# A change to a kernel

A Trainium2 kernel in Tile. Each change is traced through the code before it is run; then its result is given, and at the end why.

## The inputs

From the reference program:

~~~python
D_MODEL = 1024
BATCH = 1
SEQ = 512
DEPTH = 1
GRID_W = 64
CTX_LEN = 256
D_HYENA = 512
HYENA_ORDER = 2
FILTER_EMB = 33
FILTER_WIDTH = 64
FILTER_TARGET = 1e-2
FAST_DECAY_PCT = 0.3
SLOW_DECAY_PCT = 1.5
N_HEADS = 4
HEAD_DIM = 64
D_ATTN = N_HEADS * 2 * HEAD_DIM
ROPE_BASE = 10000.0
Q_BLOCK = 128
D_FF = ((8 * D_MODEL + 3 * 256 - 1) // (3 * 256)) * 256
EPS = 1e-6
OFF_Q = (HYENA_ORDER + 1) * D_HYENA
OFF_K = OFF_Q + D_ATTN
OFF_V = OFF_K + D_ATTN
OFF_G = OFF_V + D_ATTN
N_COLS = OFF_G + 2 * D_MODEL
DEPTH_2 = 2
N_MIXERS = 2
CHUNK = 128
GMLP_WIDTH = 2 * D_MODEL
GMLP_GROUPS = 8
GMLP_GROUP_DIM = GMLP_WIDTH // GMLP_GROUPS
FOX_HEAD_DIM = 64
FOX_HEADS = D_MODEL // FOX_HEAD_DIM
FOX_WIDTH = FOX_HEADS * FOX_HEAD_DIM
D_FF_2 = 4 * D_MODEL
N_GMLP = (DEPTH_2 + 1) // 2
N_FOX = DEPTH_2 // 2
RMS_EPS = 1e-6
LN_EPS = 1e-5
_drawn_inputs = setup_inputs
def setup_inputs(seed=0):
    out = dict(first_inputs(seed))
    for name, value in second_inputs(seed + 1).items():
        if name != "x":
            out[name + "_2"] = value
    return out
def setup_inputs(seed=0):
    import zlib
    import numpy as np
    out = dict(_drawn_inputs(seed))
    spreads = {}
    factors = {'g_mix_post': 2.955,
     'g_ffn_post': 3.081,
     'hy_conv_b': 8.0,
     'hy_f_b1': 3.416,
     'hy_f_b2': 2.826,
     'hy_f_freq': 8.0,
     'lambda_q1': 8.0,
     'lambda_k1': 8.0,
     'lambda_q2': 3.493,
     'att_subln_g': 4.174,
     'gmlp_ln_g_2': 7.426,
     'gmlp_ln_b_2': 7.322,
     'fox_q_g_2': 8.0,
     'fox_k_g_2': 8.0,
     'mix_norm_g_2': 3.221}
    for name, (base, spread) in spreads.items():
        noise = np.random.default_rng([zlib.crc32(name.encode()), seed]).standard_normal(out[name].shape)
        drawn = base * np.exp(spread * noise) if base else spread * noise
        out[name] = __import__('jax').numpy.asarray(drawn.astype(out[name].dtype))
    for name, factor in factors.items():
        out[name] = (out[name] * factor).astype(out[name].dtype)
    return out
~~~

## The kernel

This version passes the check below. Parts that the changes do not touch are left out, as marked.

~~~python
import math
from contextlib import ExitStack
import numpy as np
import concourse.bass as bass
import concourse.tile as tile
from concourse import mybir
F32 = mybir.dt.float32
F32R = mybir.dt.float32r
I32 = mybir.dt.int32
AF = mybir.ActivationFunctionType
ALU = mybir.AluOpType
AX = mybir.AxisListType
P = 128
T = 512
D = 1024
KD = D // P
LC = 256
NH = 4
FF = 2816
NFT = FF // P
FF2 = 4096
E2 = 2048
FH = 16
RT2 = math.sqrt(0.5)
V_BADA, V_GMIXPRE, V_GMIXPOST, V_GFFNPRE, V_GFFNPOST = 0, 48, 56, 64, 72
V_MIX2, V_MLP2 = 80, 96
V_CW, V_CB = 112, 148
V_SUBLN, V_LNG, V_LNB, V_QG, V_KG = 160, 161, 177, 193, 194
V_N = 195
def host_consts():
# ... lines 31 to 60 left out
    L = T
# ... lines 62 to 67 left out
    zc = z[idx].T
    deltas = np.abs(np.linspace(math.log(1e-2) / 1.5, math.log(1e-2) / 0.3, 512, dtype=f4))
    dec = np.exp((-t[:, None] * deltas[None, :]).astype(f4).astype(np.float64))
    decc = dec[idx]
    decc[L] = 0.0
    decc = decc.reshape(4, 2, P, 512).transpose(0, 2, 1, 3).reshape(4, P, 1024)
    half = 16
    inv = (f4(10000.0) ** (-np.arange(half, dtype=f4) / f4(half))).astype(f4)
    pos = np.arange(T)
    d = np.arange(P) % 64
# ... lines 78 to 88 left out
    return {
        "dft": dft.astype(f4), "zc": zc.astype(f4), "decay": decc.astype(f4), "rope": rope.astype(f4),
        "sel": sel.astype(f4),
        "bones": bones.astype(f4), "ident": np.eye(P, dtype=f4),
    }
def host_layout(inp):
    g = {k: np.asarray(v) for k, v in inp.items()}
    o = {}
    def col(v):
        return np.asarray(v).reshape(-1, P).T
    def wa(w):
        k, n = w.shape
        return w.reshape(k // P, P, n // P, P).transpose(2, 1, 0, 3).reshape(n // P, P, k)
    def wb(w):
        k, n = w.shape
        return w.reshape(k // 256, 2, P, n // 512, 512).transpose(3, 0, 2, 1, 4).reshape(n // 512, k // 256, P, 1024)
    def pair(a):
        n, _, k = a.shape
        return a.reshape(n // 2, 2, P, k).transpose(0, 2, 1, 3).reshape(n // 2, P, 2 * k)
    o["x"] = g["x"][0].reshape(4, P, D)
    o["ctx"] = g["ctx"][0].reshape(2, P, D)
    o["cc"] = np.stack([g["c"][0], g["c_ctx"]]).reshape(2, KD, P).transpose(2, 1, 0).reshape(P, 2 * KD)
    o["c_row"] = np.stack([g["c"][0], g["c_ctx"]])
# ... lines 112 to 155 left out
        o[f"w_m1_{i}"] = wa(g["mlp_w1_2"][i])
        o[f"w_m2_{i}"] = wa(g["mlp_w2_2"][i])
    o.update(host_consts())
    return {k: np.ascontiguousarray(v) for k, v in o.items()}
class VTile:
    def __init__(self, pool, shape, dtype, name):
        self.pool, self.shape, self.dtype, self.name = pool, tuple(shape), dtype, name
        self.writers, self.readers = [], []
        self.fin = 0.0
        self.real = None
class View:
    __slots__ = ("t", "ops", "part", "free")
    def __init__(self, t, ops=(), part=None, free=None):
        self.t, self.ops = t, ops
        self.part = part if part is not None else np.arange(t.shape[0])
        self.free = free if free is not None else np.arange(int(np.prod(t.shape[1:]))).reshape(t.shape[1:])
    @property
    def shape(self):
        return (len(self.part),) + self.free.shape
    def _with(self, op, part, free):
        return View(self.t, self.ops + (op,), part, free)
    def __getitem__(self, idx):
        i = idx if isinstance(idx, tuple) else (idx,)
        return self._with(("get", idx), self.part[i[0]], self.free[i[1:]] if i[1:] else self.free)
    def bitcast(self, dt):
        return self._with(("bitcast", dt), self.part, self.free)
    def unsqueeze(self, ax):
        return self._with(("unsqueeze", ax), self.part, np.expand_dims(self.free, ax - 1))
    def to_broadcast(self, shape):
        return self._with(("to_broadcast", shape), self.part, np.broadcast_to(self.free, tuple(shape[1:])))
    def rearrange(self, pat, **sizes):
        lhs, rhs = [x.split("(") for x in pat.split("->")]
        names = lhs[1].split(")")[0].split()
        head = lhs[0].split()
        assert len(head) == 1 and rhs[0].split()[0] == head[0]
        n = self.free.shape[0]
        known = int(np.prod([sizes[a] for a in names if a in sizes]))
        dims = [sizes[a] if a in sizes else n // known for a in names]
        out = rhs[0].split()[1:]
        return self._with(("rearrange", pat, sizes), self.part, self.free.reshape(dims).transpose([names.index(a) for a in out]))
    def resolve(self):
        ap = self.t.real
        for op in self.ops:
            if op[0] == "get":
                ap = ap[op[1]]
            elif op[0] == "rearrange":
                ap = ap.rearrange(op[1], **op[2])
            else:
                ap = getattr(ap, op[0])(op[1])
        return ap
    def region(self):
        if self.t.pool in PSUM_POOLS:
            return (0, P, int(self.free.min()) // T, int(self.free.max()) // T + 1)
        return (int(self.part[0]), int(self.part[-1]) + 1, int(self.free.min()), int(self.free.max()) + 1)
PSUM_POOLS = ("ps",)
def overlap(a, b):
    return a is None or b is None or (a[0] < b[1] and b[0] < a[1] and a[2] < b[3] and b[2] < a[3])
class Op:
    __slots__ = ("i", "eng", "call", "args", "kw", "preds", "succs", "cost", "allocs", "gate", "table", "start", "end", "npred", "ready", "lead", "bytes")
ACT_TABLE = {"Exp": "e", "Tanh": "e", "Ln": "l", "Silu": "s", "Sin": "s", "Gelu_apprx_tanh": "u"}
DMA_ENG = {"sync": "SP", "gpsimd": "POOL", "scalar": "ACT"}
class Recorder:
    def __init__(self):
        self.ops = []
        self.gate, self.lead = [], 8000.0
        for e in ("tensor", "vector", "scalar", "gpsimd", "sync"):
            setattr(self, e, RecEngine(self, e))
    def add(self, eng, call, args, kw):
        op = Op()
        op.i, op.call, op.args, op.kw = len(self.ops), call, args, kw
        op.eng = eng
        op.gate, op.lead, op.allocs = list(self.gate), self.lead, []
        outs, ins = [], []
        vs = [a for a in args if isinstance(a, View)]
        if "out" in kw:
            outs.append(kw["out"])
            ins += vs
        elif vs and vs[0] is args[0]:
            outs.append(vs[0])
            ins += vs[1:]
        else:
            ins += vs
        if call == "tensor_tensor_reduce":
            outs.append(ins.pop())
        if kw.get("accum_out") is not None:
            outs.append(kw["accum_out"])
        ins += [v for k, v in kw.items() if k not in ("out", "accum_out") and isinstance(v, View)]
        preds = set()
        for v in ins:
            t, r = v.t, v.region()
            preds.update(o for o, q in t.writers if overlap(q, r))
            assert t.writers, (t.name, call)
        for v in outs:
            t, r = v.t, v.region()
            preds.update(o for o, q in t.writers if overlap(q, r))
            preds.update(o for o, q in t.readers if overlap(q, r))
        for v in ins:
            v.t.readers.append((op.i, v.region()))
        for v in outs:
            t, r = v.t, v.region()
            if not t.writers:
                op.allocs.append(t)
            if r is not None:
                inside = lambda q: q is not None and r[0] <= q[0] and q[1] <= r[1] and r[2] <= q[2] and q[3] <= r[3]
                t.writers = [w for w in t.writers if not inside(w[1])]
                t.readers = [w for w in t.readers if not inside(w[1]) or w[0] == op.i]
            t.writers.append((op.i, r))
        preds.discard(op.i)
        op.preds = preds
        self.cost(op, outs, ins)
        self.ops.append(op)
        return op
    def cost(self, op, outs, ins):
        n = max([int(np.prod(v.shape[1:])) for v in ins] + [int(np.prod(v.shape[1:])) for v in outs])
        psum = any(v.t.pool in PSUM_POOLS for v in ins + outs)
        op.table, op.bytes = None, 0
        c = op.call
        if c == "dma_start":
            v = (outs + ins)[0]
            op.bytes = 4 * int(np.prod(v.shape))
            op.cost = 60.0 if op.eng == "SP" else 1000.0
        elif op.eng == "PE":
            n = int(np.prod(outs[0].shape[1:]))
            if c == "transpose":
                op.cost = 107.0
            else:
                wide = any(v.t.dtype == F32 and not any(o[0] == "bitcast" for o in v.ops) for v in ins)
                op.cost = max(107.0, n * (1.67 if wide else 0.4215))
        elif op.eng == "DVE":
            fast = c in ("tensor_copy", "tensor_scalar", "memset") and not psum
            op.cost = n * (0.521 if fast else 1.042) + 65.0
        elif op.eng == "ACT":
            op.cost = n * 0.833 + 93.0 + (93.0 if op.kw.get("accum_out") is not None else 0.0)
            extra = [a for a in op.args[2:] if isinstance(a, View)] + [v for k, v in op.kw.items() if k in ("scale", "bias") and isinstance(v, View)]
            op.cost += 93.0 * bool(extra) + 50.0 * (len(extra) > 1)
            f = op.args[2] if c == "activation" else None
            op.table = ACT_TABLE.get(f.name) if f is not None else None
        else:
            op.cost = (n * 165.0 + 300.0) if op.kw.get("op") == ALU.pow else n * 2.2 + 100.0
    def schedule(self, caps, ahead=4000, backlog=8000.0):
        import heapq
        ops = self.ops
        for o in ops:
            o.succs, o.npred, o.ready, o.start, o.end = [], len(o.preds), 0.0, None, None
        uses, span = {}, {}
        for o in ops:
            for v in self.views(o):
                span[v.t] = (span.get(v.t, (o.i,))[0], o.i)
        load = {p: np.zeros(len(ops) + 1, np.int32) for p in caps}
        for t, (a, b) in span.items():
            if t.pool in caps:
                load[t.pool][a:b + 1] += 1
        for p in caps:
            assert load[p].max() <= caps[p], (p, load[p].max(), caps[p], ops[int(load[p].argmax())].i)
        for o in ops:
            for p in o.preds:
                ops[p].succs.append(o.i)
            for t in {v.t for v in self.views(o)}:
                uses[t] = uses.get(t, 0) + 1
        free = dict(caps)
        engs = ("SP", "PE", "ACT", "DVE", "POOL")
        avail = {e: [] for e in engs}
        ready = {e: [] for e in engs}
        busy = {e: 0.0 for e in engs}
        table = None
        bw = 0.0
        events = []
        head = 0
        def push(o):
            heapq.heappush(avail[o.eng], (o.ready, o.i))
        for o in ops:
            if not o.npred:
                push(o)
        now = 0.0
        heapq.heappush(events, (0.0, 0, None))
        done = 0
        while done < len(ops):
            if not events:
                left = [o for o in ops if o.start is None][:5]
                raise RuntimeError(f"stuck at {now}: {[(o.i, o.eng, o.call, [t.name for t in o.allocs]) for o in left]} {free}")
            now = events[0][0]
            while events and events[0][0] <= now:
                _, _, ev = heapq.heappop(events)
                if ev is not None:
                    free[ev] += 1
            progress = True
            while progress:
                progress = False
                while head < len(ops) and ops[head].start is not None:
                    head += 1
                for e in engs:
                    if busy[e] > now:
                        continue
                    while avail[e] and avail[e][0][0] <= now:
                        heapq.heappush(ready[e], heapq.heappop(avail[e])[1])
                    pick, skipped, alt = None, [], None
                    while ready[e]:
                        i = heapq.heappop(ready[e])
                        o = ops[i]
                        if i - head > ahead:
                            skipped.append(i)
                            break
                        ok = True
                        need = {}
                        for t in o.allocs:
                            if t.pool in caps:
                                need[t.pool] = need.get(t.pool, 0) + 1
                        for p, k in need.items():
                            if free[p] < k or (i > head and load[p][head:i].max() + k > caps[p]):
                                ok = False
                        if ok and o.gate:
                            for g in o.gate:
                                if ops[g].start is None or ops[g].end > now + o.lead:
                                    ok = False
                                    if ops[g].start is not None:
                                        heapq.heappush(events, (ops[g].end - o.lead, -1, None))
                                    break
                        if ok and o.call == "dma_start" and bw > now + backlog:
                            ok = False
                            heapq.heappush(events, (bw - backlog, -1, None))
                        if ok and e == "ACT" and o.table and table and o.table != table and alt is None:
                            alt = i
                            continue
                        if ok and alt is not None and i - alt > 300:
                            skipped.append(i)
                            break
# ... lines 382 to 384 left out
                        skipped.append(i)
                        if len(skipped) > 60:
                            break
                    if pick is None and alt is not None:
                        pick, alt = alt, None
                    if alt is not None:
                        skipped.append(alt)
                    for s in skipped:
                        heapq.heappush(ready[e], s)
                    if pick is None:
                        if avail[e]:
                            heapq.heappush(events, (avail[e][0][0], -1, None))
                        continue
                    o = ops[pick]
                    progress = True
                    cost = o.cost
                    if e == "ACT" and o.table and o.table != table:
                        cost += 1283.0
                        table = o.table
                    o.start = now
                    busy[e] = now + cost
                    if o.call == "dma_start":
                        bw = max(bw, now + cost) + o.bytes / 330.0
                        o.end = bw + 2000.0
                    else:
                        o.end = now + cost
                    done += 1
                    heapq.heappush(events, (busy[e], -1, None))
                    for t in o.allocs:
                        if t.pool in caps:
                            free[t.pool] -= 1
                            load[t.pool][head:o.i] += 1
                    for t in {v.t for v in self.views(o)}:
                        uses[t] -= 1
                        t.fin = max(t.fin, o.end)
                        if not uses[t] and t.pool in caps:
                            load[t.pool][head:span[t][1] + 1] -= 1
                            heapq.heappush(events, (t.fin + 100.0, o.i, t.pool))
                    for s in o.succs:
                        q = ops[s]
                        lat = 0.0 if q.eng == o.eng == "PE" else (60.0 if q.eng == o.eng else 200.0)
                        q.ready = max(q.ready, o.end + lat)
                        q.npred -= 1
                        if not q.npred:
                            push(q)
                            heapq.heappush(events, (max(q.ready, now), -1, None))
        self.total = max(o.end for o in ops)
        return sorted(ops, key=lambda o: (o.start, o.i))
    @staticmethod
    def views(o):
        return [v for v in list(o.args) + list(o.kw.values()) if isinstance(v, View)]
    def issue(self, nc, order, pools):
        names = {"PE": nc.tensor, "DVE": nc.vector, "ACT": nc.scalar, "POOL": nc.gpsimd, "SP": nc.sync}
        for o in order:
            for v in self.views(o):
                t = v.t
                if t.real is None:
                    t.real = pools[t.pool](t)
            args = [a.resolve() if isinstance(a, View) else a for a in o.args]
            kw = {k: a.resolve() if isinstance(a, View) else a for k, a in o.kw.items()}
            getattr(names[o.eng], o.call)(*args, **kw)
class RecEngine:
    ENG = {"tensor": "PE", "vector": "DVE", "scalar": "ACT", "gpsimd": "POOL", "sync": "SP"}
    def __init__(self, rec, name):
        self._rec, self._eng = rec, self.ENG[name]
    def __getattr__(self, call):
        return lambda *a, **k: self._rec.add(self._eng, call, a, k)
class Builder:
    def __init__(self, ctx, tc, A, out, dbg=None):
        self.ctx, self.tc, self.A, self.out, self.dbg = ctx, tc, A, out, dbg or {}
        self.nc = tc.nc
        self.uid = 0
        self.bg = []
        self.ada_i, self.ada_on = 0, False
    def pump(self, n=1):
        for _ in range(n):
            if self.bg:
                self.bg.pop(0)()
                if self.ada_on and self.ada_i < 24:
                    self.ada_step()
    def nm(self, s):
        self.uid += 1
        return f"{s}_{self.uid}"
    def a(self, dt=F32, n=T):
        return View(VTile("a", [P, T], dt, self.nm("a")))
    def t(self, dt=F32):
        return View(VTile("t", [P, T], dt, self.nm("t")))
    def s(self, n, dt=F32):
        return View(VTile("s", [P, 32], dt, self.nm("s")))[:, :n]
    def w(self, pool, dt, name):
        return View(VTile(pool, [P, 1024], dt, name))
    def ps(self):
        return View(VTile("ps", [P, T], F32, self.nm("ps")))
    def dump(self, name, aps):
        if name in self.dbg:
            for dst, src in zip(self.dbg[name], aps):
                self.nc.gpsimd.dma_start(dst, src)
    def wload(self, src, after=()):
        nc = self.nc
        nc.gate = [w[0] for v in after for w in v.t.writers]
        n = src.shape[-1]
        raw = self.w("wr", F32, self.nm("wr"))
        hi = self.w("wh", F32R, self.nm("wh"))
        lo = self.w("wl", F32R, self.nm("wl"))
        nc.sync.dma_start(raw[:, :n], src)
        nc.gate = []
        nc.scalar.copy(hi[:, :n], raw[:, :n])
        nc.vector.tensor_tensor(lo[:, :n], raw[:, :n], hi[:, :n].bitcast(F32), op=ALU.subtract)
        return hi, lo
    def wkeep(self, src, after=()):
        nc = self.nc
        nc.gate = [w[0] for v in after for w in v.t.writers]
        raw = self.w("wr", F32, self.nm("wr"))
        nc.sync.dma_start(raw[:], src)
        nc.gate = []
        return [self.split(raw[:, e * T:(e + 1) * T]) for e in range(2)]
    def split(self, src, n=T, pool=None):
        nc = self.nc
        hi, lo = self.a(F32R), self.a(F32R)
        nc.scalar.copy(hi[:, :n], src)
        nc.vector.tensor_tensor(lo[:, :n], src, hi[:, :n].bitcast(F32), op=ALU.subtract)
        return hi, lo
# ... lines 507 to 519 left out
    def dup(self, x):
        out = []
        for i in range(2):
            d = self.a(F32R)
            for j in range(2):
                self.nc.gpsimd.dma_start(d[64 * j:64 * j + 64], x[64 * i:64 * i + 64])
            out.append(d)
        return out
    def mm3(self, ps, w, x, start, stop):
        mm = self.nc.tensor.matmul
        mm(ps, w[0], x[0], start=start, stop=False)
        mm(ps, w[0], x[1], start=False, stop=False)
        mm(ps, w[1], x[0], start=False, stop=stop)
    def lin(self, chunks, X, evac, extra=None):
        kt = sum(c[1] for c in chunks)
        ps = self.ps()
# ... lines 536 to 545 left out
    def tok_rms(self, xs, r):
        nc = self.nc
        m = self.s(3)
        for e in range(2):
            junk = self.t()
            nc.scalar.activation(junk[:], xs[e], AF.Square, scale=1.0 / 32, accum_out=m[:, e:e + 1])
        nc.vector.scalar_tensor_tensor(m[:, 2:3], m[:, 0:1], 1e-6, m[:, 1:2], op0=ALU.add, op1=ALU.add)
        nc.gpsimd.tensor_tensor(r, m[:, 2:3], self.mhalf[:, :1], op=ALU.pow)
    def to_feat(self, ys):
        out = []
        for e in range(2):
            ps = self.ps()
            for k in range(4):
                self.nc.tensor.transpose(ps[:, k * P:(k + 1) * P], ys[e][:, k * P:(k + 1) * P], self.ident[:])
                out.append(ps[:, k * P:(k + 1) * P])
        return out
    def tok_scaled(self, xs, r):
        ys = []
        for e in range(2):
            y = self.t()
            self.nc.vector.tensor_scalar(y[:], xs[e], r, None, op0=ALU.mult)
            ys.append(y)
        return ys
    def modulated(self, fs, G, sh, dst):
        nc = self.nc
        for k, f in enumerate(fs):
            if k % 4 == 0:
                tk = self.t()
            t = tk[:, (k % 4) * P:(k % 4 + 1) * P]
            if k % 2:
                nc.scalar.activation(t, f, AF.Identity, scale=G[:, k:k + 1], bias=sh[:, k:k + 1])
            else:
                nc.vector.tensor_scalar(t, f, G[:, k:k + 1], sh[:, k:k + 1], op0=ALU.mult, op1=ALU.add)
            nc.scalar.copy(dst[k][0], t)
            nc.vector.tensor_tensor(dst[k][1], t, dst[k][0].bitcast(F32), op=ALU.subtract)
    def load_tok(self, src, n=4):
        out = []
        for c in range(n):
            xc = [self.a(), self.a()]
            for e in range(2):
                self.nc.sync.dma_start(xc[e][:], src[c][:, e * T:(e + 1) * T])
            out.append(xc)
        return out
    def spill_tok(self, xt):
        out = []
        for xc in xt:
            d = View(VTile("dram", [P, D], F32, self.nm("xd")))
            for e in range(2):
                self.nc.gpsimd.dma_start(d[:, e * T:(e + 1) * T], xc[e][:])
            out.append(d[:])
        return out
# ... lines 597 to 612 left out
    def rsqrt(self, v, n, div, eps, r=None):
        nc = self.nc
        m = self.s(n)
        nc.vector.tensor_scalar(m, v, 1.0 / div, eps, op0=ALU.mult, op1=ALU.add)
        if r is None:
            r = self.s(n)
        nc.gpsimd.tensor_tensor(r, m, self.mhalf[:, :n], op=ALU.pow)
        return r
    def bcast(self, r, nch):
        R = self.ps()
        for c in range(nch):
            self.nc.tensor.transpose(R[:, c * P:(c + 1) * P], r[:, c:c + 1].to_broadcast([P, P]), self.ident[:])
        return R
    CAPS = {"a": 64, "t": 7, "s": 24, "wr": 4, "wh": 3, "wl": 3, "cb": 2, "ps": 8}
    def build(self):
        tc, A = self.tc, self.A
        self.nc = nc = Recorder()
        def const(shape, name, dt=F32):
            return View(VTile("const", shape, dt, name))
        self.const = const
        self.ident = const([P, P], "ident")
# ... lines 634 to 647 left out
        for k in range(KD):
            nc.sync.dma_start(self.out[k * P:(k + 1) * P, :], self.x[k][:])
        order = nc.schedule(self.CAPS)
        print("model", nc.total)
        ctx = self.ctx
        psum = bass.MemoryType.PSUM
        pools = {}
        def pool(key, space=None):
            kw = {"space": space} if space is not None else {}
            p = ctx.enter_context(tc.tile_pool(name=key, bufs=self.CAPS.get(key, 1), **kw))
            tag = {"tag": key} if key in self.CAPS else {}
            pools[key] = lambda t: p.tile(list(t.shape), t.dtype, **(tag or {"tag": t.name}), name=t.name)
        for key in ("const", "a", "t", "s", "wr", "wh", "wl", "cb"):
            pool(key)
        pool("dram", bass.MemoryType.DRAM)
        pool("ps", psum)
        ctx.enter_context(tc.manual_schedule())
        nc.issue(tc.nc, order, pools)
    def silu_c(self):
        nc, A = self.nc, self.A
        self.cc = self.const([P, 2 * KD], "cc")
        nc.gpsimd.dma_start(self.cc[:], A["cc"])
        self.scc = self.const([P, 2 * KD], "scc")
        nc.scalar.activation(self.scc[:], self.cc[:], AF.Silu)
        self.cb = self.c_bcast(0)
    def c_bcast(self, s):
        cb = View(VTile("cb", [P, 1024], F32, f"cb{s}"))
        self.nc.sync.dma_start(cb[:], self.A["c_row"][s:s + 1].to_broadcast([P, 1024]))
        self.nc.scalar.activation(cb[:], cb[:], AF.Silu)
        return cb
    def row_dot(self, raw, cb, out, dst):
        self.nc.vector.tensor_tensor_reduce(out, raw[:], cb[:], 1.0, 0.0, ALU.mult, ALU.add, dst)
# ... lines 680 to 709 left out
    def shift(self, j, cb, o):
        init = self.vec[:, V_BADA + j:V_BADA + j + 1]
        for e in range(2):
            junk = self.t()
            dst = self.m1[:, o + j:o + j + 1]
            self.nc.vector.tensor_tensor_reduce(junk[:], self.ada_s[j][e][:], cb[:, e * T:(e + 1) * T], 1.0, init, ALU.mult, ALU.add, dst)
            init = dst
# ... lines 717 to 741 left out
    def sin(self, ps, b, f, dsts):
# ... lines 743 to 752 left out
        top = math.pi * (1 - 2e-7)
        nc.vector.tensor_scalar(a[:], a[:], top, -top, op0=ALU.min, op1=ALU.max)
        for j, d in enumerate(dsts):
            nc.scalar.activation(d, a[64 * j:64 * j + 64], AF.Sin)
# ... lines 757 to 769 left out
        ps = self.ps()
# ... lines 771 to 773 left out
        ps = self.ps()
# ... lines 775 to 780 left out
    def dmats(self, j, n, after):
        pr = self.wkeep(self.A["dft"][j], after)
        return [tuple(q[:, (i % 4) * P:(i % 4 + 1) * P] for q in pr[i // 4]) for i in range(n)]
# ... lines 784 to 786 left out
        nc.gate = self.late if n else []
# ... lines 788 to 802 left out
        nc.gate = []
# ... lines 804 to 850 left out
        def two(f, g):
            a, b = self.t(), self.t()
            f(a[:])
            g(b[:])
            return prep(a), prep(b)
# ... lines 856 to 864 left out
    def dft2(self, m0, x0, m1, x1):
        ps = self.ps()
        self.mm3(ps[:], m0, (x0[0][:], x0[1][:]), True, False)
        self.mm3(ps[:], m1, (x1[0][:], x1[1][:]), False, True)
        return ps
    def dft_fwd(self, i, d, a, b):
        if i == 0:
            return self.dft2(d[0], a, d[1], b), self.dft2(d[2], a, d[3], b)
        return self.dft2(d[0], a, d[1], b), self.dft2(d[0], b, d[2], a)
    def dload(self, src):
        t = self.a()
        self.nc.gpsimd.dma_start(t[:], src)
        return t
    def conv(self, u, gate, n):
        nc = self.nc
        tt, stt = nc.vector.tensor_tensor, nc.vector.scalar_tensor_tensor
        inv = []
        def sb(ps):
            t = self.a()
            nc.scalar.copy(t[:], ps[:])
            return t
# ... lines 886 to 931 left out
    def block1_mix(self):
# ... lines 933 to 938 left out
        def rows(src, n, o):
            xt = self.load_tok(src, n)
            for c, xc in enumerate(xt):
                r = rx[:, o + c:o + c + 1]
                self.tok_rms([x[:] for x in xc], r)
                for x in xc:
                    nc.vector.tensor_scalar(x[:], x[:], r, None, op0=ALU.mult)
            return xt
# ... lines 947 to 970 left out
        H = list(operands(xt, self.m1[:, 16:24], self.m1[:, 0:8]))
        HC = []
        def ctx_operands():
            ct = rows(A["ctx"], 2, 4)
            cbc = self.c_bcast(1)
            for j in range(KD):
                self.shift(j, cbc, 8)
            HC.extend(operands(ct, self.m1[:, 24:32], self.m1[:, 8:16]))
# ... lines 979 to 982 left out
        def roped(ps):
            r, u = self.a(), self.t()
            nc.vector.stream_shuffle(u[:], ps[:], swap)
            tt(r[:], ps[:], rope[0][:], op=ALU.mult)
            tt(u[:], u[:], rope[1][:], op=ALU.mult)
            tt(r[:], r[:], u[:], op=ALU.add)
            return r
        Qs, Ks, Vs = {}, {}, {}
        def with_ctx(w, h, evac):
            pc = self.ps()
            def ext(k, hi, lo):
                self.mm3(pc[:, :LC], (hi, lo), HC[k], k == 0, k == KD - 1)
            self.lin([(w[h], KD)], H, lambda ps: evac(ps, pc), ext)
        def proj_q(h):
            def ev(ps):
                Qs[h] = self.stack_q(roped(ps))
            self.lin([(A["w_q"][h], KD)], H, ev)
        def proj_k(h):
            def ev(ps, pc):
                hi, lo = self.split(roped(ps)[:])
                c = self.a(F32R)
                nc.scalar.copy(c[:, :LC], pc[:, :LC])
                tt(c[:, LC:], pc[:, :LC], c[:, :LC].bitcast(F32), op=ALU.subtract)
                k1, k2, kc = self.dup(hi), self.dup(lo), self.dup(c)
                Ks[h] = [((k1[i][:], k2[i][:]), (kc[i][:, :LC], kc[i][:, LC:])) for i in range(2)]
            with_ctx(A["w_k"], h, ev)
        def proj_v(h):
            def ev(ps, pc):
# ... lines 1011 to 1018 left out
                V = self.split(pt[:])
# ... lines 1020 to 1027 left out
            def evac(ps):
                u = self.t()
                w = [vec[:, V_CW + 12 * i + j:V_CW + 12 * i + j + 1] for i in range(3)]
                nc.scalar.activation(u[:], ps[:], AF.Identity, bias=vec[:, V_CB + j:V_CB + j + 1], scale=w[1])
                stt(u[:, 1:T], ps[:, 0:T - 1], w[0], u[:, 1:T], op0=ALU.mult, op1=ALU.add)
                stt(u[:, 0:T - 1], ps[:, 1:T], w[2], u[:, 0:T - 1], op0=ALU.mult, op1=ALU.add)
                pt = self.ps()
                for c in range(4):
                    nc.tensor.transpose(pt[:, c * P:(c + 1) * P], u[:, c * P:(c + 1) * P], self.ident[:])
                ut = self.t()
                nc.scalar.copy(ut[:], pt[:])
                nc.gpsimd.dma_start(ud[j // 4][:].rearrange("q (c f) -> q c f", c=4)[:, :, (j % 4) * P:(j % 4 + 1) * P], ut[:].rearrange("q (c f) -> q c f", c=4))
# ... lines 1040 to 1057 left out
        O = self.att_norm(osb)
        Y = [None] * KD
        def att_up(pj):
            hi, lo = self.wload(A["w_attup"][pj], O[0][:1])
            for e in range(2):
                ps = self.ps()
                for k in range(4):
                    sl = slice((e * 4 + k) * P, (e * 4 + k + 1) * P)
                    self.mm3(ps[:], (hi[:, sl], lo[:, sl]), (O[k][0][:], O[k][1][:]), k == 0, k == 3)
                Y[2 * pj + e] = self.a()
                nc.scalar.mul(Y[2 * pj + e][:], ps[:], 0.5)
        def gate_att(j):
            def ev(ps):
                t = self.t()
                nc.scalar.activation(t[:], ps[:], AF.Tanh, scale=0.5)
                stt(Y[j][:], t[:], 1.0, Y[j][:], op0=ALU.add, op1=ALU.mult)
            self.lin([(A["w_g"][8 + j], KD)], H, ev)
        G = [None] * KD
        def gate_hy(j):
            def ev(ps):
                G[j] = self.a()
                nc.scalar.activation(G[j][:], ps[:], AF.Tanh, scale=0.5)
            self.lin([(A["w_g"][j], KD)], H, ev)
# ... lines 1081 to 1089 left out
        Z = []
# ... lines 1091 to 1110 left out
    def post(self, w, X, g, src, tail):
# ... lines 1112 to 1115 left out
        GP = []
# ... lines 1117 to 1122 left out
        def prods(k, c, W):
            xh, xl = X[k][0][:, c * P:(c + 1) * P], X[k][1][:, c * P:(c + 1) * P]
            for e in range(2):
                o = acc[c][e][:]
                mm(o, xh, W[e][0], start=k == 0, stop=False)
                mm(o, xh, W[e][1], start=False, stop=False)
                mm(o, xl, W[e][0], start=False, stop=k == nk - 1)
        for k in range(nk - tail):
            hi, lo = self.wload(w[k], X[k][:1])
            W = [(hi[:, e * T:(e + 1) * T], lo[:, e * T:(e + 1) * T]) for e in range(2)]
# ... lines 1133 to 1147 left out
    def spill_x(self):
        xd = [View(VTile("dram", [P, T], F32, self.nm("xd"))) for k in range(KD)]
        for k in range(KD):
            self.nc.gpsimd.dma_start(xd[k][:], self.x[k][:])
        return xd
    def load_x(self, src):
        self.x = [self.a() for _ in range(KD)]
        for k in range(KD):
            self.nc.gpsimd.dma_start(self.x[k][:], src[k])
    def diff_attention(self, Qs, Ks, Vs):
        nc, A = self.nc, self.A
        tt, stt = nc.vector.tensor_tensor, nc.vector.scalar_tensor_tensor
        NK = T + LC
# ... lines 1161 to 1171 left out
        for h in range(NH):
            Qst, Kst = Qs[h], Ks[h]
            Ax, Ac = [], []
            for c in range(4):
# ... lines 1176 to 1178 left out
                for i in range(2):
                    S = self.ps()
# ... lines 1181 to 1216 left out
    def att_norm(self, osb):
# ... lines 1218 to 1228 left out
        O = []
        for h in range(NH):
            R = self.bcast(r[:, 4 * h:4 * h + 4], 4)
# ... lines 1232 to 1235 left out
    def ffn(self, x1):
        nc, A = self.nc, self.A
        tt = nc.vector.tensor_tensor
        H = [(self.a(F32R), self.a(F32R)) for _ in range(KD)]
# ... lines 1240 to 1242 left out
        W = []
# ... lines 1244 to 1260 left out
        def evg(ps):
            t = self.t()
            nc.scalar.activation(t[:], ps[:], AF.Silu)
            keep["g"] = t
        def evu(ps):
            g = keep["g"]
            tt(g[:], ps[:], g[:], op=ALU.mult)
            hid.append(self.split(g[:]))
        ps = [self.ps() for _ in W]
# ... lines 1270 to 1284 left out
    def scaled(self, g0):
        nc = self.nc
        out = []
        for k in range(KD):
            t = self.t()
            nc.vector.tensor_scalar(t[:], self.x[k][:], self.vec[:, g0 + k:g0 + k + 1], None, op0=ALU.mult)
            out.append(self.split(t[:]))
        return out
    def norm2(self, g0):
        X = self.scaled(g0)
        r, R = self.rms_stats([x[:] for x in self.x])
        Rs = self.a()
        self.nc.scalar.copy(Rs[:], R[:])
        return X, r, Rs
    def lin_b(self, w, ng, X, evac, W):
        mm = self.nc.tensor.matmul
        def prods(ps, c, kp, hl):
            for j in range(2):
                k = 2 * kp + j
                xh, xl = X[k][0][:, c * P:(c + 1) * P], X[k][1][:, c * P:(c + 1) * P]
                mm(ps[:], xh, hl[j][0], start=k == 0, stop=False)
                mm(ps[:], xh, hl[j][1], start=False, stop=False)
                mm(ps[:], xl, hl[j][0], start=False, stop=k == KD - 1)
        def load(g, kp):
            hi, lo = self.wload(w[g, kp], X[2 * kp][:1])
            return [(hi[:, j * T:(j + 1) * T], lo[:, j * T:(j + 1) * T]) for j in range(2)]
# ... lines 1311 to 1323 left out
    def gmlp(self, x2):
        nc, A = self.nc, self.A
        tt, stt = nc.vector.tensor_tensor, nc.vector.scalar_tensor_tensor
        X = [(self.a(F32R), self.a(F32R)) for _ in range(KD)]
# ... lines 1328 to 1354 left out
        def evv(g, c, ps):
            t = self.a()
            nc.scalar.activation(t[:], ps[:], AF.Gelu_apprx_tanh, scale=r[:, c:c + 1])
            v[c][g] = t
        self.lin_b(A["w_gv"], 4, X, evv, Wv)
        Rp = self.bcast(r, 4)
        R = self.a()
# ... lines 1362 to 1381 left out
        def lin_u(j):
            def ev(ps):
                t = self.t()
                tt(t[:], ps[:], R[:], op=ALU.mult)
                nc.scalar.activation(t[:], t[:], AF.Gelu_apprx_tanh)
                us[j] = t
            self.lin([(A["w_gu"][j], KD)], X, ev)
# ... lines 1389 to 1401 left out
        for half in range(2):
            U = []
# ... lines 1404 to 1410 left out
                def evo(ps, j=j):
                    tt(self.x[j][:], self.x[j][:], ps[:], op=ALU.add)
# ... lines 1413 to 1422 left out
                def ev1(ps):
                    t, s = self.t(), self.t()
                    stt(t[:], ps[:], 0.0, R[:], op0=ALU.max, op1=ALU.mult)
                    nc.scalar.activation(s[:], t[:], AF.Square)
                    hid.append(self.split(s[:]))
                self.lin([(w1[ch * 16 + j], KD)], X, ev1)
            for j in range(KD):
                def ev2(ps, j=j):
                    tt(self.x[j][:], self.x[j][:], ps[:], op=ALU.add)
                self.lin([(w2[j][:, (2 * ch + e) * 1024:(2 * ch + e + 1) * 1024], 8) for e in range(2)], hid, ev2)
        self.dump(f"x{4 + 2 * i}", [x[:] for x in self.x])
    def fox(self):
# ... lines 1435 to 1449 left out
        ps = self.ps()
# ... lines 1451 to 1479 left out
        def proj_qk(nm_, w, g0, o, j):
            def ev(ps):
                t = self.a()
                tt(t[:], ps[:], R[:], op=ALU.mult)
# ... lines 1484 to 1498 left out
        def proj_v(j):
            def ev(ps):
                v = self.t()
                tt(v[:], ps[:], R[:], op=ALU.mult)
                pt = self.ps()
                for c_ in range(4):
                    nc.tensor.transpose(pt[:, c_ * P:(c_ + 1) * P], v[:, c_ * P:(c_ + 1) * P], self.ident[:])
                Vs[j] = self.split(pt[:])
            self.lin([(A["w_xv"][j], KD)], X, ev)
        def gate(j):
            def ev(ps):
                t = self.t()
                tt(t[:], ps[:], R[:], op=ALU.mult)
                gs[j] = self.a()
                nc.scalar.activation(gs[j][:], t[:], AF.Tanh, scale=0.5)
            self.lin([(A["w_xg"][j], KD)], X, ev)
        def projs(j):
            return [lambda: proj_qk("q", "w_xq", V_QG, 0, j), lambda: proj_qk("k", "w_xk", V_KG, 64, j), lambda: proj_v(j)]
        for f in projs(0):
            f()
        O = []
        for j in range(KD):
# ... lines 1521 to 1524 left out
            V = Vs[j]
# ... lines 1526 to 1528 left out
            for i in range(2):
# ... lines 1530 to 1539 left out
                for c_ in range(4):
                    n = (c_ + 1) * P
                    S = self.ps()
# ... lines 1543 to 1545 left out
                    L = self.a()
# ... lines 1547 to 1576 left out
            def evo(ps, j=j):
                tt(self.x[j][:], self.x[j][:], ps[:], op=ALU.add)
            self.lin([(A["w_xo"][j], KD)], G, evo)
        self.dump("x5", [x[:] for x in self.x])
def emit(tc, A, out, dbg=None):
    with ExitStack() as ctx:
        Builder(ctx, tc, A, out, dbg).build()
def kernel(**inputs):
# ... lines 1585 to 1589 left out
    for name, a in arrs.items():
        arrays[f"in_{name}_dram"] = a
        A[name] = nc.dram_tensor(f"in_{name}_dram", a.shape, mybir.dt.from_np(a.dtype), kind="ExternalInput").ap()
    out = nc.dram_tensor("out_0_dram", (D, T), F32, kind="ExternalOutput").ap()
# ... lines 1594 to 1599 left out
~~~

## The check

Each version is built for the chip and then run in the instruction-level simulator with its race detector on. The run must end, and the outputs must be finite and agree with the reference within bounds. A version can fail by a data race, a semaphore race, a deadlock, NaN or inf, wrong values, a read of memory that it has not written, or a refusal by the build. The simulator fills memory that was never written with NaN and refuses most reads of bytes that still belong to an earlier tile. Tile gives a tile its slot at its first write; tiles of one tag take their slots in the order in which the code first writes them, while other ready work may be reordered; a deadlock over slots is found when the kernel is built. The race detector takes semaphore waits and drains, with what follows from them, as order. Queue order serves between TensorE's matmuls and transposes, except in the row-tile case below; on another engine it does not order a compute instruction's write after an earlier compute instruction's read, whatever the distance. It also counts as data races, when nothing orders them, two engines on one PSUM bank and 32-partition quadrant, reads included; two matmuls from different row tiles of one tiling mode into one bank and quadrant; and two Pool instructions in which different Q7 cores both read or both write the same 16 partitions, the cores being counted from each operand's start partition. A wait on an engine's compute instruction covers its earlier compute instructions. Most reads of SBUF or PSUM bytes last written under another tensor's name are refused, padding included.

## Change 1, to the kernel above

~~~diff
--- before.py
+++ after.py
@@ -162,6 +162,7 @@
         self.pool, self.shape, self.dtype, self.name = pool, tuple(shape), dtype, name
         self.writers, self.readers = [], []
         self.fin = 0.0
+        self.slot = 0
         self.real = None
 class View:
     __slots__ = ("t", "ops", "part", "free")
@@ -213,6 +214,9 @@
 class Op:
     __slots__ = ("i", "eng", "call", "args", "kw", "preds", "succs", "cost", "allocs", "gate", "table", "start", "end", "npred", "ready", "lead", "bytes")
 ACT_TABLE = {"Exp": "e", "Tanh": "e", "Ln": "l", "Silu": "s", "Sin": "s", "Gelu_apprx_tanh": "u"}
+LATENCY = {("PE", "PE"): 2.0, ("PE", "ACT"): 198.0, ("PE", "DVE"): 197.0, ("ACT", "ACT"): 142.0, ("ACT", "DVE"): 132.0,
+           ("ACT", "PE"): 170.0, ("DVE", "DVE"): 127.0, ("DVE", "ACT"): 128.0, ("DVE", "PE"): 203.0, ("POOL", "ACT"): 61.0,
+           ("POOL", "DVE"): 60.0}
 DMA_ENG = {"sync": "SP", "gpsimd": "POOL", "scalar": "ACT"}
 class Recorder:
     def __init__(self):
@@ -273,7 +277,7 @@
         if c == "dma_start":
             v = (outs + ins)[0]
             op.bytes = 4 * int(np.prod(v.shape))
-            op.cost = 60.0 if op.eng == "SP" else 1000.0
+            op.cost = 525.0 if op.eng == "SP" else 1020.0
         elif op.eng == "PE":
             n = int(np.prod(outs[0].shape[1:]))
             if c == "transpose":
@@ -283,9 +287,10 @@
                 op.cost = max(107.0, n * (1.67 if wide else 0.4215))
         elif op.eng == "DVE":
             fast = c in ("tensor_copy", "tensor_scalar", "memset") and not psum
-            op.cost = n * (0.521 if fast else 1.042) + 65.0
+            scalars = sum(isinstance(a, View) for a in op.args[2:4]) if "scalar" in c else int(c == "tensor_tensor_reduce" and isinstance(op.args[4], View))
+            op.cost = n * (0.521 if fast else 1.042) + 68.0 + 61.0 * scalars * (n > 1)
         elif op.eng == "ACT":
-            op.cost = n * 0.833 + 93.0 + (93.0 if op.kw.get("accum_out") is not None else 0.0)
+            op.cost = n * 0.833 + (52.0 if ins[0].t.pool in PSUM_POOLS else 93.0) + (93.0 if op.kw.get("accum_out") is not None else 0.0)
             extra = [a for a in op.args[2:] if isinstance(a, View)] + [v for k, v in op.kw.items() if k in ("scale", "bias") and isinstance(v, View)]
             op.cost += 93.0 * bool(extra) + 50.0 * (len(extra) > 1)
             f = op.args[2] if c == "activation" else None
@@ -312,7 +317,7 @@
                 ops[p].succs.append(o.i)
             for t in {v.t for v in self.views(o)}:
                 uses[t] = uses.get(t, 0) + 1
-        free = dict(caps)
+        free = {p: list(range(n)) for p, n in caps.items()}
         engs = ("SP", "PE", "ACT", "DVE", "POOL")
         avail = {e: [] for e in engs}
         ready = {e: [] for e in engs}
@@ -337,7 +342,7 @@
             while events and events[0][0] <= now:
                 _, _, ev = heapq.heappop(events)
                 if ev is not None:
-                    free[ev] += 1
+                    free[ev.pool].append(ev.slot)
             progress = True
             while progress:
                 progress = False
@@ -361,7 +366,7 @@
                             if t.pool in caps:
                                 need[t.pool] = need.get(t.pool, 0) + 1
                         for p, k in need.items():
-                            if free[p] < k or (i > head and load[p][head:i].max() + k > caps[p]):
+                            if len(free[p]) < k or (i > head and load[p][head:i].max() + k > caps[p]):
                                 ok = False
                         if ok and o.gate:
                             for g in o.gate:
@@ -404,25 +409,25 @@
                     o.start = now
                     busy[e] = now + cost
                     if o.call == "dma_start":
-                        bw = max(bw, now + cost) + o.bytes / 330.0
-                        o.end = bw + 2000.0
+                        bw = max(bw, now + (1100.0 if e == "SP" else 1670.0)) + o.bytes / 340.0
+                        o.end = bw + 900.0
                     else:
                         o.end = now + cost
                     done += 1
                     heapq.heappush(events, (busy[e], -1, None))
                     for t in o.allocs:
                         if t.pool in caps:
-                            free[t.pool] -= 1
+                            t.slot = free[t.pool].pop(0)
                             load[t.pool][head:o.i] += 1
                     for t in {v.t for v in self.views(o)}:
                         uses[t] -= 1
                         t.fin = max(t.fin, o.end)
                         if not uses[t] and t.pool in caps:
                             load[t.pool][head:span[t][1] + 1] -= 1
-                            heapq.heappush(events, (t.fin + 100.0, o.i, t.pool))
+                            heapq.heappush(events, (t.fin + 100.0, o.i + 0.001 * len(events), t))
                     for s in o.succs:
                         q = ops[s]
-                        lat = 0.0 if q.eng == o.eng == "PE" else (60.0 if q.eng == o.eng else 200.0)
+                        lat = LATENCY.get((o.eng, q.eng), 160.0)
                         q.ready = max(q.ready, o.end + lat)
                         q.npred -= 1
                         if not q.npred:
@@ -654,9 +659,8 @@
         pools = {}
         def pool(key, space=None):
             kw = {"space": space} if space is not None else {}
-            p = ctx.enter_context(tc.tile_pool(name=key, bufs=self.CAPS.get(key, 1), **kw))
-            tag = {"tag": key} if key in self.CAPS else {}
-            pools[key] = lambda t: p.tile(list(t.shape), t.dtype, **(tag or {"tag": t.name}), name=t.name)
+            p = ctx.enter_context(tc.tile_pool(name=key, bufs=1, **kw))
+            pools[key] = lambda t: p.tile(list(t.shape), t.dtype, tag=f"{key}{t.slot}" if key in self.CAPS else t.name, name=t.name)
         for key in ("const", "a", "t", "s", "wr", "wh", "wl", "cb"):
             pool(key)
         pool("dram", bass.MemoryType.DRAM)
~~~

### Trace

1. The diff in order.
 - `VTile.slot = 0`: a new host-side field.
 - `LATENCY`: a new table of model latencies.
 - DMA cost becomes 525/1020; the DVE cost gains a `scalars` term; the ACT cost gains a PSUM branch reading `ins[0]`. These change the model's times, and through them the issue order.
 - `free`: from a count per pool to a list of slot numbers (a 64, t 7, s 24, wr 4, wh 3, wl 3, cb 2, ps 8).
 - The release event carries the tile, and `free[ev.pool].append(ev.slot)` returns its slot.
 - The allocation test uses `len(free[p])`.
 - DMA end time and `bw` change; `t.slot = free[t.pool].pop(0)`; the event key becomes `o.i + 0.001 * len(events)`; `lat` comes from the table.
 - Pools: `bufs=1`, tag `f"{key}{t.slot}"` for capped pools, `t.name` otherwise.

2. Can the cost lines raise an exception? `op.args[2:4]` is a slice and is safe at any length. `op.args[4]` is read only after `c == "tensor_tensor_reduce"`. In `row_dot` the arguments are `out, raw, cb, 1.0, 0.0, MULT, ADD, dst`, so index 4 is 0.0, and in `shift` it is `init`. For `scalar_tensor_tensor`, index 3 is a tensor and is counted as a scalar, which only makes the model pessimistic. `ins[0]` on ACT: `copy(hi, raw)`, `activation(out, in, f)` and `mul(Y, ps, 0.5)` each have an input, and `dma_start` is handled in an earlier branch. The printed calls are safe.

3. Heap comparison: events are now `(time, key, VTile)` or `(time, -1, None)`. Could two equal prefixes compare tiles and raise TypeError? Two `-1` entries at one time compare None with None, which are identical, so no ordering call is made. A release key is at least `o.i`, never -1. Two releases by one op add 0.001 each, as `len(events)` grows between the pushes. Two different ops would need equal times and list lengths about 1000 apart per step of `i`. The list is not expected to grow that way, so no collision is in sight.

4. Do the lists conserve slots? For `t`: range(7) gives 0..6. The first allocation pops 0, leaving six, and the seventh pops 6. The eighth finds `len` 0 and is not ok. When the last use of slot 0 starts, an event is pushed for `t.fin + 100`, and slot 0 is appended then. An op needing two tiles of a pool tests `len(free[p]) < 2` before two pops. Each tile is released once, when `uses[t]` reaches 0. Lines 382 to 384 are left out and nothing is assumed of them beyond picking `i`.

5. Is the space unchanged? Each capped pool's tiles have one byte size: `a`, `t`, `ps` are [128,512] of 4 bytes, `s` is [128,32], `wr`, `wh`, `wl` and `cb` are [128,1024]. Sixty-four tags of one buffer equal one tag of 64 buffers. `ps` has eight tags, each one 2 KiB bank, the eight banks the Trainium skill's PSUM page gives per partition. `const` and `dram` had one buffer per name before and still do. The total holds.

6. Is `slot` known when the tag is formed? `order = nc.schedule(self.CAPS)` finishes before `nc.issue`, and `pools[t.pool](t)` runs only in `issue`. Every capped tile has an allocating op, since `add` asserts `t.writers` on reads. The lambda's `key` is a parameter of `pool`, so it is not rebound by the loop.

7. Issue order within one tag. Take slot 3 of `t`: old tile X, its last use started at time u and ended at X.fin ≥ u + cost. Slot 3 is returned at X.fin + 100, so the op that allocates Y starts strictly later than every use of X. `sorted(ops, key=(start, i))` therefore puts all of X's accesses ahead of the allocating write of Y. Y's write waits only on earlier instructions; each queue can drain. First trip, middle and last behave alike under this argument, provided the allocating op is Y's first access in issue order.

8. Is it? `allocs` is set on the first recorded writer. A second writer to a disjoint region has no edge to it, because `preds` takes only overlapping regions. In `modulated`, `tk[:, 0:128]` is written by DVE (k=0, the allocator) and `tk[:, 128:256]` by ACT (k=1). Both read a transposed bank and become ready about 197 and 198 ns after PE. With DVE busy, ACT can start first, without any slot test. `issue` then creates `tk` at the ACT write, under the slot that the allocator pops later. If that slot is still held by a live tile at the ACT write, `tk`'s first write precedes accesses of the old tile under a one-buffer tag, which may be a build deadlock.

9. How wide is that window? `pop(0)` takes the longest-free slot. If the list holds m entries at the ACT write and fewer than m other `t` allocations intervene, the slot chosen was already free, and step 7's order holds. With m = 0, or with m others intervening, the slot returns after the ACT write. Under one shared tag, an early creation needed only some free buffer; with fixed slots it needs that particular one. So the exposure is slightly wider than before, not wholly new. Whether it occurs depends on the modelled times of every op, and those come partly from left-out code.

10. Other places with the same shape. `dup`: two gpsimd DMAs fill d[0:64] and d[64:128]; both sit on POOL and the lower index is tried first, so inversion needs the first to fail its slot or reservation test. `tok_rms`: `m[:, 0:1]` then `m[:, 1:2]`, both on ACT, inverted only if 24 `s` slots are exhausted. PSUM: `region()` rounds to whole banks, so four transposes into one `ps` overlap and are chained to the allocator. That closes the PSUM case firmly.

11. Can reordering race? All data edges still come from `preds`, and Tile traces the issued instructions and places the semaphores for slot reuse as well. Two engines on one bank are serialised by Tile. A TensorE sequence into one bank keeps its recorded order, since `region()` makes each piece overlap the previous; accumulation with start and stop stays in order, so `has_written` clearing is unaffected.

12. Could `schedule` itself get stuck? The reservation test `load[p][head:i].max() + k > caps[p]` is kept, so an op ahead of `head` cannot take what earlier ops need; the head's slot returns by its event. The backlog retry at `bw - backlog` is passed when time reaches it. New latencies only move times.

13. Weighing. Costs and latency change order but not edges; slots are conserved, sizes equal, and tags follow the schedule's own release times. The one open item is step 8: a disjoint writer running ahead of its allocator while its future slot is live, which may be a slot deadlock. No printed line forces it, and it needs a nearly empty `t` list at that moment. The riskiest new access is the first write under tag `t{slot}`; the release at `t.fin + 100.0` together with the sort by `start` orders it for allocating ops. The forecast is a pass, with deadlock as the runner-up.

Verdict before the run: it passes the check (chance of passing: 64 in 100).

### Result

The version deadlocked.

~~~text
DeadlockException: Deadlock detected!
Tile a_578_2433 (needed by I-2434, InstActivation from kernel.py::450) is waiting for a slot of tag 'a33' of pool 'a' (bufs=1); all of that tag's slots are held by a_224_819.
Tile ar_773_2473 (needed by I-2474, InstDMACopy from kernel.py::450) is waiting for a slot of tag 'wr2' of pool 'wr' (bufs=1); all of that tag's slots are held by wr_621_2195.
Tile a_558_2471 (needed by I-2472, InstDMACopy from kernel.py::450) is waiting for a slot of tag 'a5' of pool 'a' (bufs=1); all of that tag's slots are held by a_165_117.
Tile ps_585_2480 (needed by I-2481, InstMatmult from kernel.py::450) is waiting for a slot of tag 'ps3' of pool 'ps' (bufs=1); all of that tag's slots are held by ps_586_2409.
If the tiles on a line above must be live at the same time, raise bufs= for their tag or give some of them another tag.
  line 1598, in kernel: with tile.TileContext(nc) as tc:
~~~

## Trying a fix

Step 8 found this fault. Likely `a_578_2433`, needed by I-2434 (InstActivation), was created by a disjoint writer ahead of its allocator, while `a33` still belonged to `a_224_819`. Waits on `a5`, `wr2` and `ps3` likely follow. One start-order test in `schedule` covers `dup`, `modulated` and `tok_rms`.

~~~diff
--- before.py
+++ after.py
@@ -163,5 +163,5 @@
         self.writers, self.readers = [], []
         self.fin = 0.0
-        self.slot = 0
+        self.slot = None
         self.real = None
 class View:
@@ -369,4 +369,6 @@
                             if len(free[p]) < k or (i > head and load[p][head:i].max() + k > caps[p]):
                                 ok = False
+                        if ok and any(v.t.pool in caps and v.t.slot is None and v.t not in o.allocs for v in self.views(o)):
+                            ok = False
                         if ok and o.gate:
                             for g in o.gate:
~~~

No operation can now start before the allocator of each capped tile it touches has popped a slot. The sort by start and index then puts the old tile's uses before the new tile's first write. The head operation is never blocked, since its allocators have lower indices. Slot counts and space stay the same. The remaining risk is a different fault in left-out code or in the reordered issue; a pass is likely. Chance of passing: 85 in 100.

The patched version passed the check.

The run confirms that ordering every access after the slot's taker clears the deadlock; it does not show which writer created the first tile, a guess at left-out lines, and the patched version was not run on a chip. The patch cures the fault and gives up a disjoint writer's head start over its allocator. "The head operation is never blocked" holds of the new test only: `len(free[p]) < k` can still refuse it.

## Why change 1 failed

Tile gives a tile its slot at its first write in the issued order, as the check's rules say, while `schedule` picks the buffer when the op in `allocs` starts. With `bufs=1`, a write issued before that op can wait on accesses of the buffer's old tile that are issued behind it; it does no harm where the old tile's accesses are all issued already. Before the change one tag had `bufs` equal to the cap, so an early tile needed any free buffer.

On a chip. The build stops while the instructions are being ordered, so no program exists and nothing reaches a chip.

The trace in hindsight. Step 8 reached the mechanism: "ACT can start first, without any slot test." Step 9 then treated a shortage at that moment as a coincidence, and called the exposure "slightly wider". The printed code ties the events together. The allocator is refused by `len(free[p]) < k` or by the reservation test on the same line; the later disjoint writer has an empty `need`, so it passes the same loop. A shortage can therefore itself let the second writer overtake. After the change the tile needs one particular buffer where any had served, which is a large widening for a 64-slot pool.

Step 10 noted this for `dup` ("inversion needs the first to fail its slot or reservation test") and did not join it to step 9. Its `tok_rms` remark, "only if 24 `s` slots are exhausted", leaves out the reservation test, which can refuse with slots free, and the case in which `xs[1]` is ready before `xs[0]`. Step 7's order holds under its stated proviso, which step 8 showed to be unsecured.

Step 13 confined the danger to "a nearly empty `t` list", although step 9 had allowed for intervening allocations and the first tile in the message is in pool `a`. The copies into `dst` in `modulated` were not examined. The patched version supplies the missing proviso: an access that does not itself allocate a tile waits until that tile's `slot` is set.

To carry over. When a change pins each tile to a fixed slot chosen by a scheduler, check that the op that takes the slot is the tile's first access in issue order, or that the slot's old tile has no access left to issue at that first access. Include partial writers with no edge between them. Check too whether a shortage that holds back the allocator lets another writer pass.
